# A change to a kernel

A Trainium2 kernel in Tile. Each change is traced through the code before it is run; then its result is given, and at the end why.

## The inputs

From the reference program:

~~~python
D_MODEL = 1024
BATCH = 1
SEQ = 512
DEPTH = 2
HEAD_DIM = 64
ROPE_DIMS = HEAD_DIM // 4
ROPE_THETA = 500000.0
Q_BLOCK = 128
CONV_W = 3
CONV_WIDTH = 512
DIFF_HEADS = 4
DIFF_V_DIM = 2 * HEAD_DIM
NSA_HEADS = 8
NSA_GROUPS = 2
NSA_HPG = NSA_HEADS // NSA_GROUPS
CMP_BLOCK = 32
CMP_STRIDE = 16
SEL_BLOCK = 64
SEL_TOPK = 16
N_LOCAL_SEL = 2
WINDOW = 512
PHI_HIDDEN = 128
BRANCH_WIDTH = 512
N_BRANCHES = 3
D_FF = 2816
ALPHA = (2 * DEPTH) ** 0.25
BETA = (8 * DEPTH) ** -0.25
LN_EPS = 1e-5
NEG = -1e30
BIG = 1e30
COL_SIZES = (CONV_WIDTH, CONV_WIDTH, CONV_WIDTH,
             DIFF_HEADS * 2 * HEAD_DIM, DIFF_HEADS * 2 * HEAD_DIM, DIFF_HEADS * DIFF_V_DIM,
             NSA_HEADS * HEAD_DIM, 6 * NSA_GROUPS * HEAD_DIM, N_BRANCHES * NSA_HEADS,
             N_BRANCHES * D_MODEL)
D_IN = sum(COL_SIZES)
SPLIT_POINTS = tuple(int(c) for c in np.cumsum(COL_SIZES)[:-1])
N_MIXERS = 2
N_A_LAYERS = (DEPTH + 1) // 2
N_B_LAYERS = DEPTH // 2
RMS_EPS = 1e-6
def setup_inputs(seed=0):
    out = dict(first_inputs(seed))
    for name, value in second_inputs(seed + 1).items():
        if name != "x":
            out[name + "_2"] = value
    return out
def setup_inputs(seed=0):
    import zlib
    import numpy as np
    out = dict(_drawn_inputs(seed))
    spreads = {}
    factors = {'diff_lambda': 2.957,
     'diff_subln': 6.569,
     'ffn_conv_b': 3.234,
     'a_gate_b_2': 8.0,
     'b_w1_2': 8.0,
     'b_w2_2': 8.0,
     'b_a0_2': 3.055,
     'b_a1_2': 3.023,
     'b_a2_2': 3.154,
     'b_gn_b_2': 8.0,
     'nsa_cmp_pos': 4.416,
     'a_conv_b_2': 3.256,
     'a_b_out_2': 3.48}
    for name, (base, spread) in spreads.items():
        noise = np.random.default_rng([zlib.crc32(name.encode()), seed]).standard_normal(out[name].shape)
        drawn = base * np.exp(spread * noise) if base else spread * noise
        out[name] = __import__('jax').numpy.asarray(drawn.astype(out[name].dtype))
    for name, factor in factors.items():
        out[name] = (out[name] * factor).astype(out[name].dtype)
    return out
~~~

## The kernel

This version passes the check below. Parts that the changes do not touch are left out, as marked.

~~~python
import math
from contextlib import ExitStack, contextmanager
import numpy as np
import concourse.bass as bass
import concourse.tile as tile
from concourse import mybir
F32 = mybir.dt.float32
F32R = mybir.dt.float32r
I32 = mybir.dt.int32
AF = mybir.ActivationFunctionType
OP = mybir.AluOpType
AX = mybir.AxisListType
S = 512
D = 1024
NT = 4
# ... lines 16 to 23 left out
        self.tiles, self.n = tiles, n
# ... lines 25 to 47 left out
HP = np.concatenate([np.arange(h * 64, h * 64 + 64) for h in (0, 4, 1, 5, 2, 6, 3, 7)])
class Cols:
    def __init__(self):
        self.parts, self.off, self.n = [], {}, 0
    def add(self, name, a):
        self.off[name] = (self.n, a.shape[1])
        self.parts.append(a)
        self.n += a.shape[1]
    def array(self):
        return np.ascontiguousarray(np.concatenate(self.parts, axis=1))
def const_cols():
# ... lines 59 to 61 left out
    c.add("ident", np.eye(128, dtype=np.float32))
    c.add("mask", np.where(k <= q, 0.0, NEG).astype(np.float32))
# ... lines 64 to 66 left out
    c.add("cmask", np.where(valid, 0.0, NEG).astype(np.float32).reshape(128, 128))
    c.add("cvalid", valid.astype(np.float32).reshape(128, 128))
    pos = np.arange(S, dtype=np.float32)
    inv = (np.float32(500000.0) ** (-np.arange(0, 16, 2, dtype=np.float32) / np.float32(16))).astype(np.float32)
    ang = pos[:, None] * inv[None, :]
    cs = np.cos(ang.astype(np.float64)).astype(np.float32)
    sn = np.sin(ang.astype(np.float64)).astype(np.float32)
    for nm, a in (("cos", cs), ("sin", sn)):
        a = np.concatenate([a, a], 1).reshape(NT, 128, 16).transpose(1, 0, 2).reshape(128, 64)
        c.add(nm, a)
    c.add("hsel", (np.arange(128)[:, None] // 64 == np.arange(2)[None, :]).astype(np.float32))
    return c
def rwkv_consts():
    c = Cols()
# ... lines 81 to 87 stand in the diff
    c = Cols()
    for l in range(2):
        for j in range(3):
            c.add(f"ca{l}{j}", col(p["conv_a_w"][l, j]))
            c.add(f"fc{l}{j}", col(p["ffn_conv_w"][l, j]))
        c.add(f"fb{l}", col(p["ffn_conv_b"][l]))
# ... lines 94 to 98 left out
    for nm, src in (("lcb", "a_conv_b"), ("bin", "a_b_in"), ("gb", "a_gate_b"), ("lam", "a_lambda"), ("w0", "b_w0"),
                    ("a0", "b_a0"), ("kk", "b_k_k"), ("ka", "b_k_a"), ("rk", "b_r_k"), ("gng", "b_gn_g"), ("gnb", "b_gn_b")):
        c.add(nm, col(g(src).reshape(-1)))
# ... lines 102 to 104 left out
def layout(p):
    a = {"x": np.ascontiguousarray(p["x"][0])}
    cc, vc = const_cols(), vec_cols(p)
    a["cst"], a["vec"] = cc.array(), vc.array()
# ... lines 109 to 111 left out
    for l in range(2):
        rows.append(np.concatenate([p["diff_lambda"][l].reshape(-1), np.tile(p["diff_subln"][l], 4),
                                    np.zeros(256, np.float32)]))
# ... lines 115 to 119 left out
    a["phi2"] = np.ascontiguousarray(np.concatenate([w2, w2], 3))
# ... lines 121 to 138 left out
    a["cst2"] = rwkv_consts()
# ... lines 140 to 146 left out
    a["wrwa"] = np.ascontiguousarray(np.concatenate([cols(g("b_w1")), cols(g("b_a1"))], 2)).reshape(1, 128, 1024)
    a["wrg1"] = np.ascontiguousarray(cols(g("b_g1"))).reshape(1, 128, 1024)
    tiles = lambda w: w.reshape(-1, 8, 128).transpose(1, 0, 2)
    a["wrl"] = np.ascontiguousarray(np.concatenate([tiles(g("b_w2")), tiles(g("b_a2"))], 1))
# ... lines 151 to 159 left out
    return a, cc.off, vc.off
class Core:
    def __init__(self, ctx, tc, I, out, coff, voff):
        self.tc, self.nc, self.I, self.out = tc, tc.nc, I, out
        nc = tc.nc
        P = lambda n: ctx.enter_context(tc.tile_pool(name=n, bufs=1))
        self.gb = self.sb = P("gb")
        self.nb, self.rp, self.cfg, self.nph = None, None, {}, 0
        self.wp = P("wp")
        self.ps = ctx.enter_context(tc.tile_pool(name="ps", bufs=1, space=bass.MemoryType.PSUM))
        self.dr = ctx.enter_context(tc.tile_pool(name="dr", bufs=1, space=bass.MemoryType.DRAM))
        self.coff, self.voff, self.led, self.kvd, self.open = coff, voff, {}, {}, []
        nco = sum(n for _, n in coff.values())
        nve = sum(n for _, n in voff.values())
        self.cst = self.gb.tile([128, nco], F32, name="cst")
        self.vec = self.sb.tile([128, nve], F32, name="vec")
        nc.sync.dma_start(self.cst, I["cst"])
        nc.gpsimd.dma_start(self.vec, I["vec"])
        self.ident = self.c("ident")
        self.ident_r = self.sb.tile([128, 128], F32R, name="ident_r")
        self.mask_r = self.sb.tile([128, 128], F32R, name="mask_r")
        nc.scalar.activation(self.ident_r, self.ident, AF.Copy)
        nc.scalar.activation(self.mask_r, self.c("mask"), AF.Copy)
        self.hsel = self.c("hsel")
    def c(self, n):
        o, w = self.coff[n]
        return self.cst[:, o:o + w]
    def v(self, n, j=None):
        o, w = self.voff[n]
        return self.vec[:, o:o + w] if j is None else self.vec[:, o + j:o + j + 1]
    def t(self, shape, tag, bufs, dt=F32, name=None):
        return self.sb.tile(shape, dt, tag=tag, bufs=self.cfg.get(tag, bufs), name=name or tag)
    def g(self, shape, tag, bufs, dt=F32, name=None):
        return self.gb.tile(shape, dt, tag=tag, bufs=bufs, name=name or tag)
    @contextmanager
    def phase(self, which="sb", **cfg):
        old = getattr(self, which), self.cfg
        self.nph += 1
        with self.tc.tile_pool(name=f"{which}{self.nph}", bufs=1, reuse_waits="tile") as p:
# ... lines 199 to 208 left out
    def banks(self, n):
        return [self.bank("mm") for _ in range(min(n, 3))] + [self.bank("av") for _ in range(n - 3)]
    def bank(self, tag):
        return self.ps.tile([128, 512], F32, tag=tag, bufs={"mm": 3, "av": 1, "sc": 2, "tr": 2}[tag], name=tag)
    def row(self, i, w=1024, o=0, tag=None):
        if tag:
            t = self.t([128, w], tag, 1, name="row")
        elif self.nb is not None:
            t = self.nb.tile([128, w], F32, tag="row", bufs=3, name="row")
# ... lines 218 to 221 left out
    def row_dma(self, t, i, w, o):
        src = self.I["rows"]
        self.late(self.nc.sync.dma_start(t, bass.AP(tensor=src.tensor, offset=src.offset + i * 1024 + o,
                                                    ap=[[0, 128], [1, w]])))
    def W(self, name, u):
        nc = self.nc
        w = self.I[name].shape[2]
        st = self.wp.tile([128, w], F32, tag="wst", bufs=2, name="wst")
        nc.sync.dma_start(st, self.I[name][u])
        hi = self.wp.tile([128, w], F32R, tag="whi", bufs=4, name="whi")
        lo = self.wp.tile([128, w], F32R, tag="wlo", bufs=3, name="wlo")
        nc.scalar.activation(hi, st, AF.Copy)
        nc.gpsimd.tensor_sub(lo, st, hi.bitcast(F32))
        return hi, lo
    def W_in(self, name, u, his, los):
        nc = self.nc
        st = self.wp.tile([128, 1024], F32, tag="wst", bufs=2, name="wst")
        nc.sync.dma_start(st, self.I[name][u])
        w = 1024 // len(his)
        for i, (hi, lo) in enumerate(zip(his, los)):
            s = slice(i * w, i * w + w)
            nc.scalar.activation(hi, st[:, s], AF.Copy)
# ... lines 244 to 250 left out
    def tokens(self, xT, units, evac, bank="mm"):
        mm = self.nc.tensor.matmul
        pss = self.banks(NT)
        for t in range(NT):
            ts = slice(t * 128, t * 128 + 128)
            for k, (hi, lo) in enumerate(units):
# ... lines 257 to 262 left out
        mm = self.nc.tensor.matmul
        mm(out, lh, rh, start=start, stop=False)
        mm(out, lh, rl, start=False, stop=False)
        return mm(out, ll, rh, start=False, stop=stop)
    def split(self, hi, lo, src, scale=1.0):
        nc = self.nc
        nc.scalar.activation(hi, src, AF.Copy, scale=scale)
        if scale == 1.0:
            nc.vector.tensor_sub(lo, src, hi.bitcast(F32))
        else:
            nc.vector.scalar_tensor_tensor(lo, src, scale, hi.bitcast(F32), op0=OP.mult, op1=OP.subtract)
    def lead(self, name, us, xT):
        w = [self.W(name, u) for u in us]
        pss = [self.bank("mm") for _ in us]
# ... lines 277 to 282 left out
        for u, ps in zip(us, pss):
            self.led[name, u] = ps
    def tmm(self, name, u, xT, n=512):
# ... lines 286 to 288 left out
        ps = self.bank("mm")
        nk = hi.shape[1] // 128
        for k in range(nk):
            s = slice(k * 128, k * 128 + 128)
            self.mm3(ps[:, :n], hi[:, s], lo[:, s], xT[k][0], xT[k][1], k == 0, k == nk - 1)
        return ps
    def nmm(self, name, u0, xT, evac, cb=512, nk=8, tail=1, toks=NT, t0=0, tag="mm", side=()):
        pss = self.banks(toks) if tag == "mm" else [self.bank(tag) for _ in range(toks)]
        nu = nk // 2
        units = []
        for kp in range(nu):
            units.append(self.W(name, u0 + kp))
# ... lines 301 to 308 left out
            for t, k2 in todo:
                hi, lo = units[k2]
                ts = slice(t * 128, t * 128 + 128)
                for kk in range(2):
# ... lines 313 to 319 left out
                    mm(o, xl, hi[:, s], start=False, stop=k == nk - 1)
                if k2 == nu - 1:
                    evac(t0 + t, pss[t][:, :cb])
    def rsqrt(self, v, n, iters=3):
# ... lines 324 to 330 left out
        for _ in range(iters):
# ... lines 332 to 335 left out
    def rs1(self, v, n=1.0):
# ... lines 337 to 343 left out
        for _ in range(3):
# ... lines 345 to 347 left out
    def to_T(self, src, xT, t):
        nc = self.nc
        ts = slice(t * 128, t * 128 + 128)
        for b in range(2):
            ps = self.bank("tr")
            for k in range(4):
                kk = (4 * b + k) * 128
                nc.tensor.transpose(ps[:, k * 128:k * 128 + 128], src[:, kk:kk + 128], self.ident)
            p3 = ps.rearrange("p (k t) -> p k t", k=4)
            self.split(xT[0][:, 4 * b:4 * b + 4, ts], xT[1][:, 4 * b:4 * b + 4, ts], p3)
    def big(self, shape, dt=F32R, name="big"):
        return self.g(shape, "big", 4, dt, name)
    def rows(self, name, n=1):
        return Rows([self.g([128, 1024], "x4", 4, name=name) for _ in range(4)], n)
# ... lines 362 to 371 left out
    def skew(self, gen=None):
        if gen is not None:
            self.open.append(gen)
# ... lines 375 to 378 left out
    def ln_fin(self, x, t, st, g, b, xT):
# ... lines 380 to 386 left out
        hs = [x[:, t, i * 512:i * 512 + 512] for i in range(2)]
        for i in range(1 if t == NT - 1 else 2):
            nc.scalar.activation(hs[i], hs[i], AF.Identity, bias=nm)
            nc.gpsimd.tensor_mul(hs[i], hs[i], g[:, i * 512:i * 512 + 512])
        rs = self.rs1(ve)
        yield
        if t == NT - 1:
            nc.vector.scalar_tensor_tensor(hs[1], hs[1], nm, g[:, 512:1024], op0=OP.add, op1=OP.mult)
        for i in range(2):
            nc.vector.scalar_tensor_tensor(hs[i], hs[i], rs, b[:, i * 512:i * 512 + 512], op0=OP.mult, op1=OP.add)
# ... lines 397 to 399 left out
    def rope(self, z, t, heads):
# ... lines 401 to 403 left out
        if len(shp) == 3:
            cb = cs.unsqueeze(1).to_broadcast(shp)
            sb = sn.unsqueeze(1).to_broadcast(shp)
        else:
            cb = cs.unsqueeze(1).unsqueeze(1).to_broadcast(shp)
            sb = sn.unsqueeze(1).unsqueeze(1).to_broadcast(shp)
# ... lines 410 to 416 left out
    def mixer(self, l, xT, x, xsrc):
# ... lines 418 to 421 left out
        for cb in range(2):
            def ev(t, ps, cb=cb):
                nc.scalar.activation(zkv[:, t, cb * 396:cb * 396 + 396], ps, AF.Copy)
            self.nmm(f"wkv{l}", cb * 4, xT, ev, cb=396)
        mT = self.mem_tiles(l)
        def evq(t, ps):
            nc.scalar.activation(zq[:, t, :], ps, AF.Copy)
        self.nmm(f"wq{l}", 0, xT, evq)
        gate = self.t([128, 24, NT], "gate", 1)
        kTh = [self.t([128, S], "k", 8, F32R, "kTh") for _ in range(2)]
        kTl = [self.t([128, S], "k", 8, F32R, "kTl") for _ in range(2)]
        V = [self.t([128, NT, 128], "k", 8, name="V") for _ in range(2)]
        for t in range(NT):
# ... lines 435 to 437 left out
            nc.scalar.activation(gt, zkv[:, t, 768:792], AF.Tanh, scale=0.5)
            nc.vector.tensor_scalar(gate[:, :, t], gt, 0.5, 0.5, op0=OP.mult, op1=OP.add)
        for kind in range(2):
# ... lines 441 to 443 left out
            for t in range(NT):
                o = (2 + 2 * kind) * 128
                nc.tensor.transpose(ps[:, t * 128:t * 128 + 128], zkv[:, t, o:o + 128], self.ident)
# ... lines 447 to 454 left out
        wphi = [[self.t([128, 512], "q", 8, name="wphi") for _ in range(4)] for _ in range(2)]
# ... lines 456 to 458 left out
        for a in range(2):
# ... lines 460 to 462 left out
            for t in range(NT):
                nc.tensor.transpose(ps[:, t * 128:t * 128 + 128], zkv[:, t, a * 128:a * 128 + 128], self.ident)
            for g in range(2):
                r = slice(64 * g, 64 * g + 64)
                nc.scalar.activation(KK[0:64, g, 0:512], ps[r], AF.Copy)
# ... lines 468 to 589 left out
        for w_, lst, tag, scale in ((0, dq, "q", 0.125), (1, dk, "k", 1.0)):
# ... lines 591 to 602 left out
        lr = self.row(8 + l, 256, tag="lr")
# ... lines 604 to 633 left out
        for h in range(4):
# ... lines 635 to 648 left out
            rr = self.rsqrt(ss, NT)
# ... lines 650 to 745 left out
    def ffn(self, l, x, xT, pre=None):
        nc = self.nc
        groups = [range(0, 8), range(8, 16), range(16, 22)]
        hs = {}
# ... lines 750 to 771 left out
        def down(gi):
            js = list(groups[gi])
            fin = gi == 2
            for cb in range(2):
                nu = len(js) // 2
                u0 = cb * 11 + js[0] // 2
# ... lines 778 to 787 left out
                if fin and cb == 1:
                    self.tokens([hs[j] for j in js], kept, evac)
                    continue
# ... lines 791 to 793 left out
                self.nmm(f"wn{l}", u0, [hs[j] for j in js], evac, nk=len(js),
# ... lines 795 to 820 left out
    def square(self, src, ss, i):
        j = self.nb.tile([128, 512], F32, tag="junk", bufs=1, name="junk")
        self.nc.scalar.activation(j[:, :src.shape[1]], src, AF.Square, accum_out=ss[:, i:i + 1])
# ... lines 824 to 827 left out
    def pre_norm(self, x, t, g, work, sink):
        nc = self.nc
        ss = self.nb.tile([128, 2], F32, tag="ss2", bufs=10, name="ss")
# ... lines 831 to 837 left out
        dg = self.nb.tile([128, 128], F32, tag="dg", bufs=2, name="dg")
        nc.vector.tensor_scalar(dg, self.ident, rs, None, op0=OP.mult)
        ts = slice(t * 128, t * 128 + 128)
        for b in range(2):
# ... lines 842 to 845 left out
            p3 = ps.rearrange("p (k t) -> p k t", k=4)
            if len(sink) == 2:
                self.split(sink[0][:, 4 * b:4 * b + 4, ts], sink[1][:, 4 * b:4 * b + 4, ts], p3)
            else:
                nc.scalar.activation(sink[0][:, 4 * b:4 * b + 4, ts], p3, AF.Copy)
# ... lines 851 to 856 left out
    def workset(self):
        return [[self.nb.tile([128, 512], F32, tag="work", bufs=8, name="work") for _ in range(2)] for _ in range(NT)]
    def out_proj(self, name, yT, x, post_g, pre_g, sink, bias=None, tiles=None):
# ... lines 860 to 864 left out
        ss = [self.nb.tile([128, 2], F32, tag="ss2", bufs=10, name="ss") for _ in range(NT)]
# ... lines 866 to 888 left out
    def mem_tiles(self, i):
        nc = self.nc
        mT = [[self.t([128, 2, 256], "pt", 9, F32R, "memT") for _ in range(2)] for _ in range(4)]
        if i == 0:
            tmp = lambda n: self.t([128, 512], "tmp", 5, name=n)
            g = [tmp("row") for _ in range(2)]
            for b in range(2):
                self.row_dma(g[b], ROW_MEM, 512, b * 512)
            for t in range(2):
# ... lines 898 to 900 left out
                for b in range(2):
                    w.append(tmp("mem"))
# ... lines 903 to 905 left out
                for b in range(2):
                    nc.vector.scalar_tensor_tensor(w[b], w[b], rs, g[b], op0=OP.mult, op1=OP.mult)
                    ps = self.bank("tr")
                    for k in range(4):
                        nc.tensor.transpose(ps[:, k * 128:k * 128 + 128], w[b][:, k * 128:k * 128 + 128], self.ident)
                    p3 = ps.rearrange("p (k t) -> p k t", k=4)
                    for k2 in range(2):
                        m = mT[2 * b + k2]
                        ts = slice(t * 128, t * 128 + 128)
                        self.split(m[0][:, :, ts], m[1][:, :, ts], p3[:, 2 * k2:2 * k2 + 2, :])
# ... lines 916 to 923 left out
    def mem_proj(self, i, mk):
# ... lines 925 to 929 left out
        for m in range(8):
            if m % 2 == 0:
                st = tmp("kst")
            ps = self.tmm(f"wck{i}", m, mk, 256)
            nc.scalar.activation(st[:, m % 2 * 256:m % 2 * 256 + 256], ps[:, 0:256], AF.Copy)
            if m % 2:
                nc.sync.dma_start(kd[:, m - 1:m + 1, :], st.rearrange("p (m t) -> p m t", m=2))
        for cb in range(2):
            def ev(t, ps, cb=cb):
                st = tmp("vst")
                nc.scalar.activation(st, ps, AF.Copy)
                nc.sync.dma_start(vd[t][:, cb * 512:cb * 512 + 512], st)
            self.nmm(f"wcv{i}", 4 * cb, mk, ev, toks=2)
# ... lines 943 to 950 left out
    def mem_split(self, kv, i):
        a, h = kv[i // 2], i % 2
        hi, lo = (a[:, j, 4 * h:4 * h + 4] if i < 2 else a[:, j, h] for j in range(2))
        self.late(self.nc.scalar.activation(hi, lo.bitcast(F32), AF.Copy))
        self.late(self.nc.gpsimd.tensor_sub(lo, lo.bitcast(F32), hi.bitcast(F32)))
    def cross(self, i, x, xT, kv, post_g, pre_g):
# ... lines 957 to 960 left out
        for m in range(8):
            ps = self.tmm(f"wcq{i}", m, xT)
            qs.append(self.pair("qqqqkkkk"[m]))
# ... lines 964 to 967 left out
        for h in range(4):
# ... lines 969 to 985 left out
            for kc in range(2):
                ps = self.bank("tr")
                for t in range(NT):
                    nc.tensor.transpose(ps[:, t * 128:t * 128 + 128], P[:, t, kc * 128:kc * 128 + 128], self.ident)
                PT.append(self.pair("pt"))
                self.split(PT[kc][0], PT[kc][1], ps)
            for c in range(2):
# ... lines 993 to 997 left out
                o.append(self.pair("qqqqkkkk"[m]))
# ... lines 999 to 1001 left out
        def tiles(i):
            if i % 2 == 0:
                hold.append(self.big([128, 2, 2, 1024], name="wres"))
# ... lines 1005 to 1008 left out
    def mlp(self, i, x, xT, post_g, pre_g, sink):
# ... lines 1010 to 1012 left out
        hs = {}
        def up(j):
# ... lines 1015 to 1018 left out
            hs[j] = self.pair("qk"[j % 2])
            self.split(hs[j][0], hs[j][1], r)
        work = self.workset()
        ss = [self.nb.tile([128, 2], F32, tag="ss2", bufs=10, name="ss") for _ in range(NT)]
        gp = self.row(post_g)
        gn = self.row(pre_g) if pre_g is not None else None
        if sink == []:
            sink.append(self.big([128, KC, S], F32, "hn"))
        def down(gi):
# ... lines 1028 to 1030 left out
            for cb in range(2):
                def evac(t, ps, cb=cb):
                    if gi == 0:
                        nc.scalar.activation(work[t][cb], ps, AF.Copy)
# ... lines 1035 to 1041 left out
                if fin and cb == 1:
                    self.tokens([hs[j] for j in js], kept, evac)
                    continue
# ... lines 1045 to 1047 left out
                self.nmm(f"wmd{i}", cb * 16 + js[0] // 2, [hs[j] for j in js], evac, nk=len(js),
# ... lines 1049 to 1059 left out
        for gi, g in enumerate(groups):
# ... lines 1061 to 1064 left out
    def rglru(self, x, xT):
# ... lines 1066 to 1073 left out
        nc.scalar.activation(s, s, AF.Exp, scale=-1.0)
# ... lines 1075 to 1096 left out
        def conv_in(h):
            conv, cs = [], []
            for c in range(2):
# ... lines 1100 to 1104 left out
                nc.scalar.activation(cv, u, AF.Identity, scale=self.v("lc3", m), bias=self.v("lcb", m))
# ... lines 1106 to 1108 left out
                conv.append(cv)
                cs.append(self.pair("k"))
# ... lines 1111 to 1113 left out
        last = None
        for h in range(4):
# ... lines 1116 to 1120 left out
            for g in range(2):
                hi, lo = self.W("wlg", 4 * g + h)
                for c in range(2):
# ... lines 1124 to 1129 left out
                    act.append(nc.scalar.activation(gt, ps, AF.Tanh, scale=0.5, bias=hb[:, 8 * g + m:8 * g + m + 1]))
                    gts[g, c] = gt
            if last is not None:
                for a in act:
                    self.in_turn(a, last)
            aa, sqs = [], []
            for c in range(2):
# ... lines 1137 to 1139 left out
                act.append(nc.scalar.activation(a, gts[0, c], AF.Exp, scale=m4[:, m:m + 1], bias=m4[:, m:m + 1]))
                act.append(nc.scalar.activation(sq, gts[0, c], AF.Tanh, scale=p2[:, m:m + 1], bias=p2[:, m:m + 1]))
                aa.append(a)
                sqs.append(sq)
            for c in range(2):
                last = nc.scalar.activation(sqs[c], sqs[c], AF.Sqrt)
                for a in act:
                    self.in_turn(last, a)
                act = [last]
            for c in range(2):
# ... lines 1150 to 1159 left out
                self.in_turn(ins, last)
                last = ins
                nc.vector.tensor_mul(hh, hh, y)
                self.split(yT[0][:, m, :], yT[1][:, m, :], hh, 0.5)
        T2 = self.newT()
        self.out_proj("wlo", self.pairs(yT), x, ROW_G + 1, ROW_G + 2, T2, bias=ROW_BOUT,
                      tiles=[lambda g=g: self.halves(g) for g in (["k"] * 4, ["k"] * 4, ["pt"] * 4, ["q"] * 4)])
# ... lines 1167 to 1177 stand in the diff
            nc.vector.tensor_scalar(K[nm], self.v(src), a, b, op0=OP.mult, op1=OP.add)
        om = self.t([128, 48], "om", 1)
        o = self.voff["mu0"][0]
        nc.vector.tensor_scalar(om, self.vec[:, o:o + 48], -1.0, 1.0, op0=OP.mult, op1=OP.add)
        four = lambda name, dt=F32: self.g([128, 1024], "x4", 4, dt, name)
        K["M"], K["A"] = four("M"), four("A")
        K["wa"], K["g"] = ([a[:, 0:512], a[:, 512:1024]] for a in (four("wa", F32R), four("hg", F32R)))
        K["tmp"] = self.t([128, 256], "itmp", 1)
        iv = K["iv"] = self.t([128, 256], "iv", 1)
        b = [self.big([128, KC, S], F32R, f"mx{i}") for i in range(3)]
# ... lines 1188 to 1196 stand in the diff
            nc.vector.scalar_tensor_tensor(m[:, 1:], hn[:, k, :S - 1], self.v(f"mu{j}", k), m[:, 1:],
                                           op0=OP.mult, op1=OP.add)
            return m
        def mixT(j, out, ks, a, o):
            for i, k in enumerate(ks):
                m = mix(j, k)
                out.append((a[:, o + 2 * i, :], a[:, o + 2 * i + 1, :]))
                self.split(*out[-1], m)
        def raw(name):
# ... lines 1206 to 1216 stand in the diff
        ss = self.bank("sc")
        self.lead_k("wrk", range(3), mk)
        w = raw("wrwa")
        hid = self.bank("av")
        for m in range(8):
            ps = self.tmm("wrk", m, mk)
            evac(m, 0, ps)
            sq = self.t([128, 512], "ksq", 2)
            nc.scalar.activation(sq, ps, AF.Square, scale=self.v("kk", m))
            for h in range(2):
                nc.tensor.matmul(ss[64 * h:64 * h + 64, 0:256], sel(m), sq[:, h * 256:h * 256 + 256],
# ... lines 1228 to 1236 left out
        nc.scalar.activation(f[64:128], hid[64:128], AF.Copy)
        self.split(K["wa"][0], K["wa"][1], f)
        mixT(0, mr, range(4, 8), b[0], 0)
        sv = self.t([128, 256], "eb", 4, name="sv")
        nc.vector.tensor_scalar(sv, ss[:, 0:256], 1e-30, None, op0=OP.max)
        self.rsqrt_w(iv, sv)
        nc.vector.tensor_scalar(iv, iv, 1e12, None, op0=OP.min)
# ... lines 1244 to 1246 left out
        for h in range(2):
            nc.sync.dma_start(ivd[h], iv[64 * h:64 * h + 16])
        st = {}
        late = []
        def prep(cs, h, end=False, after=None):
            for c in cs:
# ... lines 1253 to 1255 left out
                late.append(st[c, h])
# ... lines 1257 to 1264 left out
        ps = self.bank("mm")
# ... lines 1266 to 1268 left out
        nc.scalar.activation(f, ps, AF.Tanh, scale=0.5)
# ... lines 1270 to 1277 left out
        def vproj(cb, t0, toks, tag="mm"):
            def ev(t, ps):
                v = self.t([128, 512], "ea", 4, name="v")
                nc.scalar.activation(v, ps, AF.Copy)
# ... lines 1282 to 1284 left out
        oT = [[None] * 8 for _ in range(2)]
# ... lines 1286 to 1299 left out
        K["UV"] = q(b2, 4, 4).rearrange("p (n c s) -> p n c s", n=2, c=8)
# ... lines 1301 to 1316 left out
    def lead_k(self, name, us, xT):
        w = [self.W(name, u) for u in us]
        pss = [self.bank("mm") for _ in us]
# ... lines 1320 to 1323 left out
        for u, ps in zip(us, pss):
            self.led[name, u] = ps
    def rsqrt_w(self, y, v):
        nc = self.nc
        b = self.t([128, 256], "eb", 4, name="rb")
        nc.vector.tensor_scalar(y.bitcast(I32), v.bitcast(I32), -0.5, MAGIC, op0=OP.mult, op1=OP.add)
        for _ in range(3):
            nc.vector.tensor_mul(b, y, v)
            nc.vector.scalar_tensor_tensor(b, b, -0.5, y, op0=OP.mult, op1=OP.mult)
            nc.vector.scalar_tensor_tensor(y, b, 1.5, y, op0=OP.add, op1=OP.mult)
    def W2(self, name, u):
        nc = self.nc
        st, hi, lo = (self.t([128, 128], n, b, dt) for dt, n, b in ((F32, "w2s", 2), (F32R, "w2h", 3), (F32R, "w2l", 3)))
        nc.sync.dma_start(st, self.I[name][u])
# ... lines 1338 to 1343 stand in the diff
        cc = lambda nm: K[nm][:, c:c + 1]
        ch = lambda ap: ap.rearrange("p (n s) -> p n s", n=4)
        ts = slice(h * 256, h * 256 + 256)
        hi, lo = self.W2("wrl", c)
        bk, gg = K["ws"][2 * h + c // 4]
        bk, gg = bk[:, c % 4 * 512:c % 4 * 512 + 512], gg[:, c % 4 * 1024:c % 4 * 1024 + 1024]
        BK = bk.rearrange("p (n a s) -> p n a s", n=4, a=2)
        BN = bk.rearrange("p (n s) -> p n s", n=4)
# ... lines 1352 to 1358 stand in the diff
        pw, pa = ps[:, 0:256], self.bank("tr")[:, 0:256]
        self.mm3(pw, hi[r0], lo[r0], wa[0][r0], wa[1][r0], True, True)
        self.mm3(pa, hi[r1], lo[r1], wa[0][r1], wa[1][r1], True, True)
        nc.scalar.activation(tw, pw, AF.Tanh, scale=0.5, bias=cc("w0h"))
        nc.scalar.activation(ta, pa, AF.Tanh, scale=0.5, bias=cc("a0h"))
        ins = nc.vector.tensor_scalar(tw, tw, 1.0, None, op0=OP.add)
        if after is not None:
            self.in_turn(ins, after)
        nc.vector.tensor_tensor_scan(L, K["scan"], tw, 0.0, op0=OP.mult, op1=OP.add)
        nc.gpsimd.tensor_sub(tw, L, tw)
        nc.scalar.activation(tw, tw, AF.Exp, scale=-KAP)
        nc.scalar.activation(Pm, L, AF.Exp, scale=-KAP)
        nc.scalar.activation(L, L, AF.Exp, scale=KAP)
        PC = self.t([128, 4], "PC", 12)
        nc.vector.tensor_copy(PC, ch(Pm)[:, :, 63])
# ... lines 1374 to 1392 stand in the diff
        nc, K = self.nc, self.rk
        mm = nc.tensor.matmul
        BK, G, kr = s["BK"], s["G"], s["kr"]
        flat = lambda ap: ap.rearrange("p a b -> p (a b)")
        for g in range(2):
# ... lines 1398 to 1407 stand in the diff
        bon = s["bon"] = self.t([128, 2, 2], "bon", 12)
        nc.scalar.activation(bon, tp[:, 0:4].rearrange("p (t h) -> p t h", t=2), AF.Copy)
        for n in range(4):
            nc.tensor.transpose(tp[:, n * 128:n * 128 + 128], flat(BK[:, n]), self.ident)
        nc.scalar.activation(s["bk"], tp, AF.Copy)
    def rwkv_inverse1(self, u, e):
        nc, K = self.nc, self.rk
        md = self.dr.tile([32, 64, 64], F32, name=f"md{u}")
        ad = self.dr.tile([32, 32, 32], F32, name=f"ad{u}")
        eng = nc.sync
# ... lines 1418 to 1424 stand in the diff
        tmp = K["tmp"]
        half, rows = (lambda b: slice(q0 + 32 * b, q0 + 32 * b + 32)), (lambda b: slice(32 * b, 32 * b + 32))
        for b in range(2):
            eng.dma_start(M[half(b)], md[:, rows(b), rows(b)])
        nc.gpsimd.memset(K["A"][q1], 0.0)
        nc.gpsimd.memset(K["A"][q1, 0::33], 1.0)
        for s in range(31):
            n, m = 31 - s, s + 1
            t3 = tmp[q1, 0:n * m].rearrange("p (a b) -> p a b", a=n)
            e.tensor_tensor(t3, M[q1, s, s + 1:].unsqueeze(2).to_broadcast([64, n, m]),
                            A[q1, s, 0:m].unsqueeze(1).to_broadcast([64, n, m]), op=OP.mult)
            ins = e.tensor_tensor(A[q1, s + 1:, 0:m], A[q1, s + 1:, 0:m], t3, op=OP.add)
        eng.dma_start(ad, A[half(0)])
        nc.scalar.activation(M[q1], A[q1].rearrange("p t s -> p s t"), AF.Copy)
        for b in (1, 0):
            eng.dma_start(md[:, rows(b), rows(b)], M[half(b)])
        a = K["A11", u % 2] = self.t([128, 16, 32], "ksq", 2, name="A11")
        for u0, m, o in us:
# ... lines 1443 to 1449 stand in the diff
        nc, K = self.nc, self.rk
        mm = nc.tensor.matmul
        ps = self.bank("av")
        Z = self.t([128, 512], "ea", 4, name="Z").rearrange("p (u s) -> p u s", u=16)
        p4 = ps.rearrange("p (u s) -> p u s", u=16)
        G = K["ws"][u][1].rearrange("q (u x c) -> q u x c", u=16, x=2)
# ... lines 1456 to 1469 stand in the diff
        banks, last_mm = [self.bank("mm") for _ in range(2)], {}
        hs2 = [slice(64 * g, 64 * g + 64) for g in range(2)]
        V = K["v"][h * 256:h * 256 + 256, c0 * 128:c0 * 128 + 512]
        def mm(i, *a, **kw):
            ins = nc.tensor.matmul(*a, **kw, skip_group_check=True)
            if i // 2 in last_mm:
                self.in_turn(ins, last_mm[i // 2])
            last_mm[i // 2] = ins
        for n in range(4):
            p = n % 2
            ns = slice(n * 64, n * 64 + 64)
            vr, ur = slice(64 * p, 64 * p + 64), slice(64 * (1 - p), 64 * (1 - p) + 64)
# ... lines 1482 to 1520 stand in the diff
        for s in sts:
            s["Y"], s["vb"] = s["BN"][:, 0:2, :], s["BN"][:, 2:4, :]
            v4 = s["vb"].rearrange("p t (h d) -> p t h d", h=2)
            nc.gpsimd.tensor_tensor(v4, v4, s["bon"].unsqueeze(3).to_broadcast([128, 2, 2, 64]), op=OP.mult)
    def rwkv_post(self, q0, h, sts):
        nc, K = self.nc, self.rk
        b4 = lambda ap: ap.unsqueeze(2).to_broadcast([128, 4, 64])
        f = lambda nm: self.t([128, 256], "eb", 4, name=nm)
        ts = slice(h * 256, h * 256 + 256)
        mean, var = self.t([128, 16], "sm16", 4), self.t([128, 16], "sm16", 4)
        y4 = [s["Y"].rearrange("p t (h d) -> p (t h) d", h=2) for s in sts]
        for i, y in enumerate(y4):
            nc.vector.tensor_reduce(mean[:, 4 * i:4 * i + 4], y, axis=AX.X, op=OP.add)
        nc.vector.tensor_scalar(mean, mean, 1.0 / 64, None, op0=OP.mult)
        for i, y in enumerate(y4):
# ... lines 1536 to 1542 left out
        for i, s in enumerate(sts):
# ... lines 1544 to 1547 left out
            for t in range(2):
                nc.tensor.transpose(ps[:, t * 128:t * 128 + 128], s["Y"][:, t, :], self.ident)
                nc.tensor.transpose(ps[:, 256 + t * 128:256 + t * 128 + 128], vb[:, t, :], self.ident)
# ... lines 1551 to 1554 left out
            nc.scalar.activation(o, ps[:, 0:256], AF.Identity, scale=self.v("gng", c), bias=self.v("gnb", c))
            nc.vector.tensor_add(o, o, ps[:, 256:512])
            nc.vector.tensor_mul(o, o, pg)
            oT = self.rp.tile([128, 2, 256], F32R, tag="rk", bufs=16, name="oT")
            nc.scalar.activation(oT[:, 0, :], o, AF.Copy)
            nc.gpsimd.tensor_sub(oT[:, 1, :], o, oT[:, 0, :].bitcast(F32))
            out.append((oT[:, 0, :], oT[:, 1, :]))
        return out
P_OFF = [0, 128, 384, 768]
def build(tc, I, out, coff, voff, stop=None, start=None):
    with ExitStack() as ctx:
# ... lines 1566 to 1626 left out
        with k.phase("rp"):
# ... lines 1628 to 1651 left out
~~~

## The check

Each version is built for the chip and then run in the instruction-level simulator with its race detector on. The run must end, and the outputs must be finite and agree with the reference within bounds. A version can fail by a data race, a semaphore race, a deadlock, NaN or inf, wrong values, a read of memory that it has not written, or a refusal by the build. The simulator fills memory that was never written with NaN and refuses most reads of bytes that still belong to an earlier tile. Tile gives a tile its slot at its first write; tiles of one tag take their slots in the order in which the code first writes them, while other ready work may be reordered; a deadlock over slots is found when the kernel is built. The race detector takes semaphore waits and drains, with what follows from them, as order. Queue order serves between TensorE's matmuls and transposes, except in the row-tile case below; on another engine it does not order a compute instruction's write after an earlier compute instruction's read, whatever the distance. It also counts as data races, when nothing orders them, two engines on one PSUM bank and 32-partition quadrant, reads included; two matmuls from different row tiles of one tiling mode into one bank and quadrant; and two Pool instructions in which different Q7 cores both read or both write the same 16 partitions, the cores being counted from each operand's start partition. A wait on an engine's compute instruction covers its earlier compute instructions. Most reads of SBUF or PSUM bytes last written under another tensor's name are refused, padding included.

## Change 1, to the kernel above

~~~diff
--- before.py
+++ after.py
@@ -81,7 +81,7 @@
     c.add("scan", np.tile((np.arange(256) % 64 != 0).astype(np.float32)[None, :], (128, 1)))
     s = np.arange(128)[:, None] % 64
     t = np.arange(64)[None, :]
-    c.add("g", np.concatenate([(s < t), (s <= t)], 1).astype(np.float32))
+    c.add("g", np.concatenate([(s <= t), (s < t), (s < t), (s <= t)], 1).astype(np.float32))
     c.add("sel", (np.arange(80)[None, :] == 14 + np.arange(128)[:, None] // 64).astype(np.float32))
     return c.array()
 def vec_cols(p):
@@ -1167,11 +1167,11 @@
         return self.pairs(T2)
     def rwkv(self, x, hn, xsrc):
         nc = self.nc
-        cst = self.t([128, 464], "cst2", 1)
+        cst = self.t([128, 592], "cst2", 1)
         nc.gpsimd.dma_start(cst, self.I["cst2"])
         K = self.rk = {}
-        K["scan"], K["gmask"] = cst[:, 0:256], cst[:, 256:384]
-        sel = lambda m: cst[:, 398 - 2 * m:462 - 2 * m]
+        K["scan"], K["gmask"] = cst[:, 0:256], cst[:, 256:512]
+        sel = lambda m: cst[:, 526 - 2 * m:590 - 2 * m]
         for nm, src, a, b in (("w0h", "w0", 0.5, 0.0), ("a0h", "a0", 0.5, 0.0), ("nkk", "kk", -1.0, 0.0),
                               ("ka1", "ka", 0.5, 0.0), ("ka2", "ka", -0.5, 1.0)):
             K[nm] = self.t([128, 8], "lru", 5)
@@ -1188,9 +1188,7 @@
         b3 = hn.rearrange("p k s -> p (k s)")
         q = lambda a, i, n: a[:, i * 512:(i + n) * 512]
         E = [self.t([128, 2048], "wse", 2) for _ in range(2)]
-        K["SB"] = [[self.t([128, 128], "SB", 16) for _ in range(2)] for _ in range(8)]
-        for a, _ in K["SB"]:
-            nc.gpsimd.memset(a, 0.0)
+        K["SB"] = [[self.t([128, 64], "SB", 16) for _ in range(2)] for _ in range(8)]
         def mix(j, k):
             m = self.t([128, 512], "ea", 4, name="mix")
             nc.scalar.activation(m, hn[:, k, :], AF.Copy, scale=om[:, 8 * j + k:8 * j + k + 1])
@@ -1206,11 +1204,13 @@
             w = self.wp.tile([128, 1024], F32, tag="wst", bufs=2, name="wraw")
             nc.sync.dma_start(w, self.I[name][0])
             return w
-        K["kr"] = [[self.rp.tile([128, 2, 256], F32, tag="rk", bufs=16, name="kr") for _ in range(8)]
+        K["kr"] = [[self.rp.tile([128, 512], F32, tag="rk", bufs=16, name="kr") for _ in range(8)]
                    for _ in range(2)]
         def evac(m, i, ps):
             for h in range(2):
-                nc.scalar.activation(K["kr"][h][m][:, i, :], ps[:, h * 256:h * 256 + 256], AF.Copy)
+                to = self.kr_views(K["kr"][h][m])[i]
+                src = ps[:, h * 256:h * 256 + 256]
+                nc.scalar.activation(to, self.like(src, i), AF.Copy)
         mk, mr, mv = [], [], []
         mixT(2, mk, range(4), b[0], 0)
         mixT(2, mk, range(4, 8), b[1], 0)
@@ -1338,6 +1338,13 @@
         nc.scalar.activation(hi, st, AF.Copy)
         nc.gpsimd.tensor_sub(lo, st, hi.bitcast(F32))
         return hi, lo
+    def kr_views(self, a):
+        return (a.rearrange("p (a w) -> p a w", a=2)[:, :, 64:192],
+                a.rearrange("p (a b s) -> p a b s", a=2, b=4)[:, :, 0::3, :])
+    def like(self, ap, i):
+        if i == 0:
+            return ap.rearrange("p (a w) -> p a w", a=2)
+        return ap.rearrange("p (a b s) -> p a b s", a=2, b=2)
     def rwkv_prep(self, c, h, after):
         nc, K = self.nc, self.rk
         mm = nc.tensor.matmul
@@ -1352,7 +1359,8 @@
         G = gg.rearrange("p (u n s) -> p u n s", u=2, n=4)
         tw, L, Pm, ta = (gg[:, i * 256:i * 256 + 256] for i in range(4))
         kr = K["kr"][h][c]
-        k, r = kr[:, 0, :], kr[:, 1, :]
+        k, r = self.kr_views(kr)
+        lk, lr = (lambda ap: self.like(ap, 0)), (lambda ap: self.like(ap, 1))
         r0, r1 = slice(0, 64), slice(64, 128)
         wa = [w[:, ts] for w in K["wa"]]
         ps = self.bank("sc")
@@ -1374,19 +1382,20 @@
         nk = self.t([128, 256], "eb", 4, name="nk")
         for g in range(2):
             nc.sync.dma_start(nk[64 * g:64 * g + 64], K["ivd"][h, 2 * c + g:2 * c + g + 1].to_broadcast([64, 256]))
-        nc.vector.scalar_tensor_tensor(nk, k, cc("nkk"), nk, op0=OP.mult, op1=OP.mult)
+        nc.vector.scalar_tensor_tensor(lk(nk), k, cc("nkk"), lk(nk), op0=OP.mult, op1=OP.mult)
         bks = [BK[:, p::2, 1 - p, :] for p in range(2)]
         for p in range(2):
             nc.vector.scalar_tensor_tensor(bks[p], ch(ta)[:, p::2], 1.0, ch(nk)[:, p::2], op0=OP.add, op1=OP.mult)
         for p in range(2):
             nc.vector.scalar_tensor_tensor(bks[p], bks[p], -0.5, ch(L)[:, p::2], op0=OP.mult, op1=OP.mult)
         nc.vector.tensor_scalar(ta, ta, cc("ka1"), cc("ka2"), op0=OP.mult, op1=OP.add)
-        nc.vector.tensor_mul(ta, ta, k)
-        nc.vector.tensor_mul(k, nk, tw)
+        nc.vector.tensor_mul(lk(ta), lk(ta), k)
+        nc.vector.tensor_mul(k, lk(nk), lk(tw))
         for p in range(2):
             nc.vector.tensor_mul(BK[:, p::2, p, :], ch(ta)[:, p::2], ch(L)[:, p::2])
-        nc.vector.scalar_tensor_tensor(nk, r, self.v("rk", c), ta, op0=OP.mult, op1=OP.mult)
-        nc.gpsimd.tensor_mul(r, r, Pm)
+        for a in range(2):
+            nc.vector.scalar_tensor_tensor(lr(nk)[:, a], r[:, a], self.v("rk", c), lr(ta)[:, a], op0=OP.mult, op1=OP.mult)
+        nc.gpsimd.tensor_mul(r, r, lr(Pm))
         return dict(c=c, kr=kr, BK=BK, bk=bk, BN=BN, G=G, PC=PC, rka=nk,
                     M=gg.rearrange("q (u x c) -> q u x c", u=4, x=2))
     def rwkv_chunks(self, s):
@@ -1398,10 +1407,10 @@
             rr = slice(64 * g, 64 * g + 64)
             ps = self.bank("sc" if g else "tr")
             for n in range(4):
-                mm(ps[:, n * 128:n * 128 + 128], flat(BK[rr, n]), kr[rr, :, n * 64:n * 64 + 64],
+                mm(ps[:, n * 128:n * 128 + 128], flat(BK[rr, n]), kr[rr, n * 128:n * 128 + 128],
                    start=True, stop=True)
-            p3, mk = ps.rearrange("p (n s) -> p n s", n=4), K["gmask"].unsqueeze(1).to_broadcast([128, 4, 128])
-            nc.vector.tensor_mul(G[:, g], p3, mk)
+            p3, mk = ps.rearrange("p (n s) -> p n s", n=2), K["gmask"].unsqueeze(1).to_broadcast([128, 2, 256])
+            nc.vector.tensor_mul(G[:, g].rearrange("p (n m) s -> p n (m s)", m=2), p3, mk)
         tp = self.bank("tr")
         for t in range(2):
             mm(tp[:, 2 * t:2 * t + 2], s["rka"][:, t * 128:t * 128 + 128], self.hsel, start=True, stop=True)
@@ -1418,7 +1427,7 @@
         G = K["ws"][u][1].rearrange("q (u x c) -> q u x c", u=16, x=2)
         us = [(64 * (1 - p), G[:, :, p], slice(16 * p, 16 * p + 16)) for p in range(2)]
         for u0, m, o in us:
-            eng.dma_start(md[o].rearrange("u s t -> s u t"), m[u0:u0 + 64, :, 0:64])
+            eng.dma_start(md[o].rearrange("u s t -> s u t"), m[u0:u0 + 64, :, u0:u0 + 64])
         q0 = u % 2 * 64
         q1 = slice(q0, q0 + 64)
         M, A = (K[nm].rearrange("p (s t) -> p s t", s=32) for nm in "MA")
@@ -1443,7 +1452,7 @@
             eng.dma_start(a[u0:u0 + 32], ad[o].rearrange("u s t -> s u t"))
         for b in (1, 0):
             for u0, m, o in us:
-                eng.dma_start(m[u0 + 32 * b:u0 + 32 * b + 32, :, 32 * b:32 * b + 32],
+                eng.dma_start(m[u0 + 32 * b:u0 + 32 * b + 32, :, u0 + 32 * b:u0 + 32 * b + 32],
                               md[o, rows(b), rows(b)].rearrange("u s t -> s u t"))
         return ins
     def rwkv_inverse2(self, u, sts):
@@ -1456,14 +1465,14 @@
         hf = [(slice(64 * (1 - p), 64 * (1 - p) + 32), slice(64 * (1 - p) + 32, 64 * (1 - p) + 64)) for p in range(2)]
         for i in range(16):
             for p, (lo_, hi_) in enumerate(hf):
-                mm(p4[hi_, i], G[lo_, i, p, 32:64], K["A11", u % 2][lo_, i], start=True, stop=True)
+                mm(p4[hi_, i], G[lo_, i, p, hi_], K["A11", u % 2][lo_, i], start=True, stop=True)
         for lo_, hi_ in hf:
             nc.scalar.activation(Z[hi_], p4[hi_], AF.Copy)
         for i in range(16):
             for p, (lo_, hi_) in enumerate(hf):
-                mm(p4[lo_, i], Z[hi_, i], G[hi_, i, p, 32:64], start=True, stop=True)
+                mm(p4[lo_, i], Z[hi_, i], G[hi_, i, p, hi_], start=True, stop=True)
         for p, (lo_, hi_) in enumerate(hf):
-            nc.vector.tensor_copy(G[lo_, :, p, 32:64], p4[lo_])
+            nc.vector.tensor_copy(G[lo_, :, p, hi_], p4[lo_])
     def rwkv_steps(self, u, sts):
         nc, K = self.nc, self.rk
         h, c0 = u // 2, u % 2 * 4
@@ -1482,39 +1491,36 @@
             first, last = h == 0 and n == 0, h == 1 and n == 3
             UV = K["UV"][:, p, c0:c0 + 4]
             nc.sync.dma_start(UV[vr], V[ns].rearrange("s (c d) -> s c d", c=4))
-            S0 = [K["SB"][c0 + i][1 - p] for i in range(4)]
-            Yp, Rp = ([banks[i // 2][:, (2 * (i % 2) + j) * 128:(2 * (i % 2) + j) * 128 + 128] for i in range(4)]
-                      for j in range(2))
+            S0, S2 = ([K["SB"][c0 + i][a] for i in range(4)] for a in (1 - p, p))
+            A, B = ([banks[i // 2][:, (2 * (i % 2) + j) * 128:(2 * (i % 2) + j) * 128 + 128] for i in range(4)]
+                    for j in range(2))
             R = []
             for i, s in enumerate(sts):
-                if not first:
-                    mm(i, Rp[i][ur], s["kr"][:, 0, ns], S0[i], start=True, stop=False)
+                for hs in hs2 if not first else ():
+                    mm(i, A[i][:, hs], s["kr"][hs, n * 128:n * 128 + 128], S0[i][hs], start=True, stop=False)
                 for g, hs in enumerate(hs2):
-                    mm(i, Rp[i][ur, hs], s["G"][vr, g, n, 0:64], UV[vr, i, hs], start=first, stop=True)
+                    mm(i, A[i][:, hs], s["G"][vr, g, n, :], UV[vr, i, hs], start=first, stop=True)
                 R.append(self.t([128, 128], "R", 7))
-                nc.scalar.activation(R[i][ur], Rp[i][ur], AF.Copy)
+                nc.scalar.activation(R[i][ur], A[i][ur], AF.Copy)
+            if not first and not last:
+                for i, s in enumerate(sts):
+                    nc.scalar.activation(S2[i], S0[i], AF.Copy, scale=s["PC"][:, n:n + 1])
             for i, s in enumerate(sts):
                 for g, hs in enumerate(hs2):
-                    mm(i, Rp[i][ur, hs], s["G"][ur, g, n, 0:64], R[i][ur, hs], start=True, stop=True)
-                nc.scalar.activation(UV[ur, i], Rp[i][ur], AF.Copy)
+                    mm(i, B[i][ur, hs], s["G"][ur, g, n, ur], R[i][ur, hs], start=True, stop=True)
+                nc.scalar.activation(UV[ur, i], B[i][ur], AF.Copy)
             for i, s in enumerate(sts if not last else ()):
-                S2 = K["SB"][c0 + i][p]
+                for hs in hs2:
+                    mm(i, B[i][hs, 0:64], s["BN"][:, n, hs], UV[:, i, hs], start=True, stop=True)
                 if first:
-                    mm(i, Rp[i], s["BN"][:, n], UV[:, i], start=True, stop=True)
-                    for hs in hs2:
-                        nc.scalar.activation(S2[hs, hs], Rp[i][hs, hs], AF.Copy, scale=s["PC"][hs, n:n + 1])
-                    continue
-                mm(i, Rp[i], self.ident, S0[i], start=True, stop=False)
-                for hs in hs2:
-                    mm(i, Rp[i][hs, hs], s["BN"][:, n, hs], UV[:, i, hs], start=False, stop=True)
-                nc.scalar.activation(S2, Rp[i], AF.Copy, scale=s["PC"][:, n:n + 1])
+                    nc.scalar.activation(S2[i], B[i][:, 0:64], AF.Copy, scale=s["PC"][:, n:n + 1])
+                else:
+                    nc.vector.scalar_tensor_tensor(S2[i], B[i][:, 0:64], s["PC"][:, n:n + 1], S2[i],
+                                                   op0=OP.mult, op1=OP.add)
             for i, s in enumerate(sts):
-                if not first:
-                    mm(i, Yp[i][vr], s["kr"][:, 1, ns], S0[i], start=True, stop=False)
                 for g, hs in enumerate(hs2):
-                    mm(i, Yp[i][vr, hs], s["G"][:, g, n, 64:128], UV[:, i, hs], start=first, stop=True)
-                if p:
-                    nc.vector.tensor_copy(s["BN"][:, n // 2, :], Yp[i])
+                    mm(i, A[i][vr, hs], s["G"][ur, g, n, vr], UV[ur, i, hs], start=False, stop=True)
+                nc.vector.tensor_copy(s["BN"][vr, n // 2, :], A[i][vr])
         bk = K["ws"][u][0].rearrange("p (c n s) -> p c n s", c=4, n=4)
         for t in range(2):
             nc.sync.dma_start(bk[:, :, 2 + t], V[t * 128:t * 128 + 128].rearrange("s (c d) -> s c d", c=4))
~~~

### Trace

1. Hunks in order.
 - `c.add("g", ...)`: mask grows from 128 to 256 columns, order `<=, <, <, <=`.
 - `cst` becomes [128, 592]; `gmask` is 256:512; `sel` starts at `526 - 2 * m`.
 - `SB` becomes [128, 64]; its memsets go.
 - `kr` becomes flat [128, 512]; `evac` writes through `kr_views`/`like`.
 - `rwkv_prep`: ops on `k`, `r` use the views; the `nk` product is split over `a`.
 - `rwkv_chunks`: the rhs is `kr[rr, n*128:n*128+128]`; the mask multiply goes by pairs of n.
 - `rwkv_inverse1/2`: the inverse's columns of G follow `u0`/`hi_`.
 - `rwkv_steps`: `A` and `B` replace `Yp`/`Rp` in two "mm" banks; the state products become 64-row matmuls; the state update moves to ACT and Vector.

2. Do the constants line up? scan 256 + g 256 + sel 80 = 592. The old sel base 384 + 14 = 398 becomes 512 + 14 = 526. For m = 7 the slice is 512:576, inside sel's 512:592; for m = 0 it is 526:590. The columns agree.

3. Does the kr layout match the mask? `[:, :, 64:192]` puts k of n=0 at 64:128 and k of n=1 at 128:192; `[:, :, 0::3, :]` puts r of n=0 at 0:64 and r of n=1 at 192:256. So an even chunk is [r | k] and an odd one [k | r]. The mask for an even n is [`<=`, `<`], for an odd n [`<`, `<=`]: r takes `<=`, k takes `<`, as in the old pair. With `ur = 64*(1-p)`, the k columns are exactly `ur` and the r columns `vr`. All 512 columns are written by `evac` for i=0 and i=1.

4. Prep operands: `lk` yields [128, 2, 128], the shape of k. `lr` yields [128, 2, 2, 64], the shape of r. The two-step loop over `a` covers both halves of `nk`. `to`, `src` and the Pool multiply have at most three free dims. Nothing moves partitions.

5. Inverse: for p = 0, u0 = 64, and `m[64:128, :, 64:128]` is the k block. `hi_` is 96:128, which is the old 32:64 within k. For p = 1, hi_ = 32:64. In `inverse2`, row tiles 64 and 0 write quadrants 3 and 1 in the first product and 2 and 0 in the second, so those pairs touch different quadrants.

6. Without memsets, is SB read before it is written? At h=0, n=0, `first` skips S0; `S2 = SB[c][0]` is written whole by the copy of `B[i][:, 0:64]`, whose two `hs` halves were written just before. At n=1, S0 = SB[c][0], and `S2 = SB[c][1]` is written by the scaled copy, then updated by Vector. At the last trip S2 is unused. Every read follows a full write. The Vector update has a single PSUM input, which is legal.

7. Now the new A products, trip n=1 (p=1, vr = 64:128, ur = 0:64), i=0. `for hs in hs2`: `mm(i, A[i][:, hs], s["kr"][hs, n * 128:n * 128 + 128], S0[i][hs], start=True, stop=False)`. The first contracts partitions 0:64, row tile 0, into all 128 PSUM partitions, columns 0:64 of bank 0. The second contracts 64:128, row tile 64, into all 128 partitions, columns 64:128 of the same bank. Same 64-row mode, same bank, all four quadrants. Does anything sit between them? No copy or read does. The old code had one full 128-row matmul here.

8. Does `self.in_turn(ins, last_mm[i // 2])` order their completion? The body of `in_turn` is left out. Its printed uses join instructions such as ACT to ACT, or a TensorE matmul to the previous one, where issue order is what is being asked for; no printed line shows a semaphore wait. The Trainium skill's PSUM page states that different row tiles may not access the same bank at the same time and that software must synchronise them, with wrong sums or a collision error otherwise. Tile gives two TensorE writes queue order only, which does not serve across row tiles. The pair therefore stands as unordered on the printed lines. It recurs for every i and for n = 1, 2, 3, and again at h=1.

9. The neighbours: next comes `mm(i, A[i][:, hs], s["G"][vr, g, n, :], ...)`, row tile 64 for n=1, directly after the kr pair; for n=2 it is row tile 0 directly after row tile 64. More of the same conflict. In the old trip the 64-row G product followed only a 128-row one, a different mode, and the later `G[ur]` product waited for the ACT copies into R.

10. The values, even if order held: both kr matmuls have `start=True`. The Trainium skill's PSUM page says a first-flag matmul clears the written bits of the whole 2 KiB bank over the quadrants it writes. Taking `start` as that flag, the second kr matmul clears the bits of columns 0:64, so G's `start=False` on columns 0:64 overwrites the state product. Later `A[i][vr, hs]` with `start=False` follows B's `start=True` products over all quadrants (`B[i][hs, 0:64]`), so the Y sum made earlier is overwritten. On the last trip, where those are skipped, A[1]'s starts still clear A[0]'s bits. This gives finite but wrong Y already at n=0.

11. Remaining: `tensor_copy(s["BN"][vr, n // 2, :], A[i][vr])` at n=0 writes BN column group 0 after its use as `s["BN"][:, n, hs]` at n=0; at n=2 it writes group 1, used at n=1. Tile tracks these reads. This one is harmless.

12. Weighing: two independent faults meet in `rwkv_steps`. The overwritten partial sums show only when the outputs are compared. The row-tile conflict in one bank occurs during the run at n=1, with no intervening wait printed. The one doubt is the unseen `in_turn`: were it a true completion wait, wrong values would be the result instead. The forecast is a data race in PSUM between matmuls of row tiles 0 and 64, with wrong values as the second possibility.

Verdict before the run: it fails with a data race (chance of passing: 4 in 100).

### Result

The version failed with a data race.

~~~text
PsumBankConflict: PSUM bank conflict (core 0): PE WRITE(mm_23416) and the earlier PE WRITE(mm_23416) both use PSUM bank 4, partitions 0-31, and nothing orders them: the earlier instruction is PE instruction #13392 and engine PE is only synchronized with PE instructions through #13388. PSUM collision: two Tensor Engine matmuls from different row tiles (stationary operands at SBUF partitions 0 and 64, tiling mode 64x128) write the same PSUM bank quadrant (partitions 0-127 and 0-127) without ordering. The PE array runs different row tiles of one tiling mode concurrently; on trn2 this is NRT error 1004 (PSUM_COLLISION) at 4 or more fp32 columns per matmul and silently wrong sums at 1-2 columns.
Prior Instruction I-23472 :  PE Matmult wait:S[DVE_49]>=2790 out=[dt.float32@mm_23416_set:[[512, 128], [1, 64]]] in=[dt.float32@SB_21570_set:[[64, 64], [1, 64]], dt.float32@kr_21586_set+128:[[512, 64], [1, 128]]] start_tensor_calc=True stop_tensor_calc=False tile_size=(64, 128) tile_position=(0, 0) 
Current Instruction I-23473 :  PE Matmult out=[dt.float32@mm_23416_set+64:[[512, 128], [1, 64]]] in=[dt.float32@SB_21570_set+4096:[[64, 64], [1, 64]], dt.float32@kr_21586_set+32896:[[512, 64], [1, 128]]] start_tensor_calc=True stop_tensor_calc=False tile_size=(64, 128) tile_position=(64, 0) 
~~~

## Trying a fix

Step 7 found it: I-23472 and I-23473 are the two `kr` products, tile positions (0, 0) and (64, 0), both into mm_23416, bank 4. A repair needs one full-array product from a block-diagonal state; for step 10's overwritten sums, `R` can hold the Y part.

~~~diff
--- before.py
+++ after.py
@@ -1189,5 +1189,7 @@
         q = lambda a, i, n: a[:, i * 512:(i + n) * 512]
         E = [self.t([128, 2048], "wse", 2) for _ in range(2)]
-        K["SB"] = [[self.t([128, 64], "SB", 16) for _ in range(2)] for _ in range(8)]
+        K["SB"] = [self.t([128, 128], "SB", 8) for _ in range(8)]
+        for a in K["SB"]:
+            nc.gpsimd.memset(a, 0.0)
         def mix(j, k):
             m = self.t([128, 512], "ea", 4, name="mix")
@@ -1492,18 +1494,18 @@
             UV = K["UV"][:, p, c0:c0 + 4]
             nc.sync.dma_start(UV[vr], V[ns].rearrange("s (c d) -> s c d", c=4))
-            S0, S2 = ([K["SB"][c0 + i][a] for i in range(4)] for a in (1 - p, p))
+            SB = K["SB"][c0:c0 + 4]
             A, B = ([banks[i // 2][:, (2 * (i % 2) + j) * 128:(2 * (i % 2) + j) * 128 + 128] for i in range(4)]
                     for j in range(2))
             R = []
             for i, s in enumerate(sts):
-                for hs in hs2 if not first else ():
-                    mm(i, A[i][:, hs], s["kr"][hs, n * 128:n * 128 + 128], S0[i][hs], start=True, stop=False)
+                if not first:
+                    mm(i, A[i], s["kr"][:, n * 128:n * 128 + 128], SB[i], start=True, stop=False)
                 for g, hs in enumerate(hs2):
                     mm(i, A[i][:, hs], s["G"][vr, g, n, :], UV[vr, i, hs], start=first, stop=True)
                 R.append(self.t([128, 128], "R", 7))
-                nc.scalar.activation(R[i][ur], A[i][ur], AF.Copy)
+                nc.scalar.activation(R[i], A[i], AF.Copy)
             if not first and not last:
                 for i, s in enumerate(sts):
-                    nc.scalar.activation(S2[i], S0[i], AF.Copy, scale=s["PC"][:, n:n + 1])
+                    nc.scalar.activation(SB[i], SB[i], AF.Copy, scale=s["PC"][:, n:n + 1])
             for i, s in enumerate(sts):
                 for g, hs in enumerate(hs2):
@@ -1513,13 +1515,14 @@
                 for hs in hs2:
                     mm(i, B[i][hs, 0:64], s["BN"][:, n, hs], UV[:, i, hs], start=True, stop=True)
-                if first:
-                    nc.scalar.activation(S2[i], B[i][:, 0:64], AF.Copy, scale=s["PC"][:, n:n + 1])
-                else:
-                    nc.vector.scalar_tensor_tensor(S2[i], B[i][:, 0:64], s["PC"][:, n:n + 1], S2[i],
-                                                   op0=OP.mult, op1=OP.add)
+                for hs in hs2:
+                    o, b, pc = SB[i][hs, hs], B[i][hs, 0:64], s["PC"][hs, n:n + 1]
+                    if first:
+                        nc.scalar.activation(o, b, AF.Copy, scale=pc)
+                    else:
+                        nc.vector.scalar_tensor_tensor(o, b, pc, o, op0=OP.mult, op1=OP.add)
             for i, s in enumerate(sts):
                 for g, hs in enumerate(hs2):
-                    mm(i, A[i][vr, hs], s["G"][ur, g, n, vr], UV[ur, i, hs], start=False, stop=True)
-                nc.vector.tensor_copy(s["BN"][vr, n // 2, :], A[i][vr])
+                    mm(i, A[i][vr, hs], s["G"][ur, g, n, vr], UV[ur, i, hs], start=True, stop=True)
+                nc.vector.tensor_add(s["BN"][vr, n // 2, :], A[i][vr], R[i][vr])
         bk = K["ws"][u][0].rearrange("p (c n s) -> p c n s", c=4, n=4)
         for t in range(2):
~~~

The `kr` product becomes one full-array matmul, so no row tiles 0 and 64 meet unordered; later row-tile changes follow waits on the `R` copies. One state tile per pair, updated in place after its only reader, keeps `SB` at 4 KiB per partition. `R` now lives to the end of the trip, with 7 slots for 4. The remaining risks are a left-out setting for `SB` and an unseen `evac` call; passing is likely. Chance of passing: 86 in 100.

The patched version passed the check.

The pass confirms that the collision is gone and the values agree; the patched version was not run on a chip. The patch cures the fault: one full-array `kr` product replaces the two row tiles. It gives up the [128, 64] state, its missing memsets, and the spare state tile that let an update proceed beside the old state's reader. The `R` hunk, like the in-place update, was not tested alone. The full-array product is not the only repair, as the sentence before the patch has it: two 64-row products would also be legal with a completion wait between them, or with their outputs in different banks, provided the G products that follow are kept apart from them in the same way.

## Why change 1 failed

The deciding rule stands on the Trainium skill's PSUM page: different row tiles may not write one bank and quadrant at once, and software must keep them apart. Before the change, one 128-row `kr` matmul stood here.

The second fault has its own rule, from the same page: a first-flag matmul clears the written bits of the whole bank over its quadrants, so the second `kr` start would have made the G product overwrite the state product in columns 0:64, and the last `A` products would have overwritten the earlier sums, except for odd i on the last trip. The old code opened and closed the Y sum without another start in between.

The fault is real on a chip: the page measured error 1004 at four or more fp32 columns per matmul, and these write 64.

The trace in hindsight. Steps 7 and 8 decided it. Step 10 says Y is wrong "already at n=0"; by the bit rule that holds for every i, since the `start=True` products into `B[i][hs, 0:64]` clear the bits of all quadrants of both banks before the last A products; no run shows it. Step 9's conflict of a G matmul behind the `kr` pair is not reported; the patched version keeps G's 64-row matmuls but puts a full-array one before them. Step 8 rested on the left-out `in_turn`; the result settles that it gives no completion order here. The patched version lacks the second fault: one `kr` start opens each A sum where `first` is false, and it copies all of A into R and adds R to a fresh `start=True` product. Step 5 is false in one detail: the second product of `rwkv_inverse2` takes `Z[hi_, i]`, so it runs in row tiles 96 and 32, not 64 and 0; the quadrants it names, and its conclusion, stand.

To carry over. Where matmuls of different row tiles of one tiling mode follow one another, as when a full 128-row matmul is split into two 64-row contractions, check whether they write a common PSUM bank and quadrant with nothing that orders their completion between them; issue order does not serve across row tiles.
